# A change to a kernel

A Trainium2 kernel in raw Bass. Each change is traced through the code before it is run; then its result is given, and at the end why.

## The inputs

From the reference program:

~~~python
D_MODEL = 1024
BATCH = 1
SEQ = 512
DEPTH = 2
HEAD_DIM = 64
NSA_HEADS = 8
NSA_KV_HEADS = 2
NSA_GROUP = NSA_HEADS // NSA_KV_HEADS
SB_HEADS = 8
CMP_BLOCK = 32
CMP_STRIDE = 16
SLC_BLOCK = 64
SLC_TOPK = 16
WINDOW = 512
WIN_QBLOCK = 128
SLC_QCHUNK = 64
SB_QBLOCK = 128
D_FF = 2816
CONV_WIDTH = 3
ROPE_THETA = 10000.0
RMS_EPS = 1e-6
NEG_INF = -1e30
FORCE_BONUS = 1e4
NSA_WIDTH = NSA_HEADS * HEAD_DIM
KV_WIDTH = NSA_KV_HEADS * HEAD_DIM
SB_WIDTH = SB_HEADS * HEAD_DIM
IN_SPLITS = (NSA_WIDTH, 6 * KV_WIDTH, 3 * NSA_HEADS, 3 * SB_WIDTH, 2 * D_MODEL)
IN_WIDTH = sum(IN_SPLITS)
DEPTH_2 = 1
NA_HEADS = 8
NA_WIDTH = NA_HEADS * HEAD_DIM
NA_ROWS = 8
NA_COLS = 16
GRID_W = 64
DIL_PAIRS = ((128, 1), (512, 4), (2048, 16))
NB_GROUPS = len(DIL_PAIRS)
NB_HEADS_PER_GROUP = 4
NB_HEADS = NB_GROUPS * NB_HEADS_PER_GROUP
NB_WIDTH = NB_HEADS * HEAD_DIM
ALIBI_MAX_EXP = 8.0
LOCAL_QBLOCK = 64
N_IN = 3 * NA_WIDTH + 3 * NB_WIDTH + 2 * D_MODEL
NORM_EPS = 1e-6
def setup_inputs(seed=0):
    out = dict(first_inputs(seed))
    for name, value in second_inputs(seed + 1).items():
        if name != "x":
            out[name + "_2"] = value
    return out
def setup_inputs(seed=0):
    import zlib
    import numpy as np
    out = dict(_drawn_inputs(seed))
    spreads = {}
    factors = {'ck_pe': 28.492,
     'ck_b1': 48.519,
     'cv_pe': 4.859,
     'cv_b1': 7.888,
     'conv_b': 4.051,
     'g_post_ffn': 3.237,
     'ffn1_pre_g_2': 3.345,
     'ffn1_post_g_2': 4.931,
     'na_rpb_2': 2.773,
     'mix_post_g_2': 2.782,
     'ffn2_pre_g_2': 3.945,
     'ffn2_post_g_2': 5.8}
    for name, (base, spread) in spreads.items():
        noise = np.random.default_rng([zlib.crc32(name.encode()), seed]).standard_normal(out[name].shape)
        drawn = base * np.exp(spread * noise) if base else spread * noise
        out[name] = jnp.asarray(drawn.astype(out[name].dtype))
    for name, factor in factors.items():
        out[name] = (out[name] * factor).astype(out[name].dtype)
    return out
~~~

## The kernel

This version passes the check below. Parts that the changes do not touch are left out, as marked.

~~~python
import concourse.bass as bass
from concourse import mybir
from contextlib import ExitStack
import numpy as np
P = 128
T = 512
D = 1024
KT = D // P
TT = T // P
HD = 64
FF = 2816
FT = FF // P
FH = FT // 2
DEPTH = 2
NCMP = 31
CMPL = 32
EPS = 1e-6
NEG = -1e30
FAR = 1e32
QSCALE = HD ** -0.5
NBH = 12
SLOPES = [float(np.exp2(np.float32(-8.0 * (h + 1.0) / NBH))) for h in range(NBH)]
UL = 66
VL = UL // 2
UNITS = DEPTH * UL + 103
# ... lines 26 to 31 stand in the diff
    for name, n in parts:
        cols[name] = (at, n)
        at += n
    return cols, at
CONST_COLS, CONST_N = _columns((("ident", P), ("invfreq", 1), ("sinsign", 1), ("unused", 30), ("unused_tri", P), ("causal", P), ("strictneg", P),
                                ("cmpadd", TT * NCMP), ("cmpmul", TT * NCMP), ("unused_end", 8)))
CONST_FIRST = P + 2
CONST2_COLS, CONST2_N = _columns((("dist0", 3 * P), ("dist1", P), ("dist2", P), ("namask", 3 * 32), ("sel", 2 * P), ("unused", 32)))
ORDER = (1, 4, 4)
BAND = 48
TOEP = 16 * BAND
WIN = 2 * P
NA_KIND, NA_COL, NA_V = (0, 1, 1, 2), (0, 8, 24, 32), ((0, 1), (4, 5), (5, 6), (2, 3))
V_COL = (0, 16, 32, 48, 8, 24, 40)
BAND_KEY, BAND_V = (0, 64, 192, 256), ((0, 1), (4, 5), (5, 6), (2, 3))
CH = D // 512
OUT_PARTS = ((0, 4), (4, 8))
DOWN_PARTS = ((0, 4), (4, 8), (8, 12), (12, 15), (15, 18), (18, 22))
XG = 3
XH = 2
VG = 2 * P + 24
VG_PARTS = ((0, 4), (4, 8))
VN = 4 * VG
PIECE = 256
CONVN = DEPTH * 4 * 2 * FT
TABLE_DMAS = DEPTH * (4 + 2 * 3)
TWO_PI = 2 * np.pi
TURN_PARTS = (6.28125, 0.0019340515136718750, 2 * np.pi - 6.28125 - 0.0019340515136718750)
ROUND = 1.5 * 2.0 ** 23
PI_IN = 3.1415925
def shape_constants():
    c, c2 = np.zeros((P, CONST_N), np.float32), np.zeros((P, CONST2_N), np.float32)
    def put(name, a):
        to, (at, n) = (c, CONST_COLS[name]) if name in CONST_COLS else (c2, CONST2_COLS[name])
        to[:a.shape[0], at:at + n] = a
    r = np.arange(P)
    put("ident", np.eye(P))
# ... lines 69 to 76 left out
    ok = (np.arange(NCMP) * 16 + CMPL - 1)[None, None, :] <= tok
# ... lines 78 to 93 left out
def build(nc, A, consts, consts2, toep, out):
# ... lines 95 to 99 left out
    with ctx:
# ... lines 101 to 110 left out
        zeros_bf = keep("zeros_bf", [P, P], bf16)
# ... lines 112 to 120 left out
        whi = keep("whi", [P, 2, 2048], f32r)
        with ExitStack() as same:
            wlo_sum = same.enter_context(nc.sbuf_tensor("wlo_sum", [P, 2, 2048], f32))
        wlo = keep("wlo", [P, 2, 2048], f32r)
# ... lines 125 to 131 left out
        ident = C("ident")
# ... lines 133 to 141 left out
        hh = keep("hh", [P, KT, T], f32r)
        with Region() as r:
            gp_d = r.get("gp_d", [P, D])
        hl = keep("hl", [P, KT, T], f32r)
        with Region() as r:
# ... lines 147 to 149 left out
            peT = r.get("peT", [P, DEPTH * 2, CMPL])
            cb1 = r.get("cb1", [P, DEPTH])
# ... lines 152 to 160 left out
            with Region() as q:
# ... lines 162 to 165 left out
                crows = q.get("crows", [88, 4, P])
                perows = q.get("perows", [CMPL, DEPTH * 2, P])
                gq_s = q.get("gq_s", [P, D])
                xg_s = q.get("xg_s", [P, XG, D])
            with Region() as q:
                onhi = q.get("onhi", [P, 4, T], f32r)
                onlo = q.get("onlo", [P, 4, T], f32r)
                with Region() as n:
# ... lines 174 to 183 left out
                    with Region() as m:
                        kvA = m.get("kvA", [P, 2, T])
                        kvB = m.get("kvB", [P, 2, T])
                        w1 = m.get("w1", [P, 2, CMPL, HD])
# ... lines 188 to 256 left out
                    av = n.get("av", [P, 7, 8 * HD])
                    with Region() as m:
                        bstat = m.get("bstat", [P, 3, 48])
                        lse = m.get("lse", [P, 48])
                        m.get("gap_dil", [P, 320])
                        with Region() as k:
                            dtab0 = k.get("dtab0", [P, 4, 3 * P])
                            dtab = k.get("dtab", [P, 8, P])
                            bP = k.get("bP", [P, 3, 2, WIN])
                            bPT = k.get("bPT", [P, 2, 2, WIN])
                        with Region() as k:
                            lseT = k.get("lseT", [4, 3, T])
                            alp = k.get("alp", [4, 3, T])
                            mz = k.get("mz", [4, 2, T])
                    with Region() as m:
                        avT = m.get("avT", [P, 4, T])
                        aP = m.get("aP", [P, 3, 2, WIN])
                        aPT = m.get("aPT", [P, 2, 2, WIN])
                        namask_bf = m.get("namask_bf", [P, 3, 32], bf16)
                        astat = m.get("astat", [P, 3, 32])
                with Region() as n:
                    y2hi = n.get("y2hi", [P, KT, T], f32r)
                    y2lo = n.get("y2lo", [P, KT, T], f32r)
                    ga2 = n.get("ga2", [P, T])
                    gb2 = n.get("gb2", [P, T])
        def C2(name):
            at, n = CONST2_COLS[name]
            return cst2[:, at:at + n]
        pair = [ctx.enter_context(nc.psum_tensor(f"pair{i}", [P, 2, 512], f32)) for i in range(4)]
        bank = [pair[i // 2][:, i % 2, :] for i in range(8)]
        YSUM = bank[6]
        x_in = [sem(f"x_in{i}") for i in range(TT)]
        w_loaded = [sem("w_loaded0"), sem("w_loaded1")]
        hi_ready = sem("hi_ready")
        lo_ready = sem("lo_ready")
# ... lines 292 to 298 stand in the diff
            cmp_hid cmp_act cmp_out cmp_ready cs_done cs_masked cs_exp cs_probs
            nsa_scores nsa_max nsa_exp nsa_scaled nsa_transposed nsa_copied nsa_pv nsa_ohi nsa_ofree
            sqk_act sqk_dve z_done sig_done scanned w_ready w_turned w_copied spv_done so_lo
            gates_set y_set y2_hi y_ready
            aff_done conv_done gelu_done act_mul act_hi_done act_ready
            bv_turned bv_act bv_dve aqk_act aqk_dve av_turned av_act av_dve tab_in namask_set na_scores na_biased na_exp na_scaled na_transposed na_copied na_pv na_ohi na_ofree
            bqk_act bqk_dve dtab_set dil_scores dil_biased dil_exp dil_scaled dil_transposed dil_copied dil_pv ob_copied ln_done lse_ready lseT_done lseT_ready mx_ready aexp_done
            hs_copied hs_set hs_hi hs_ready ws_set ws_hi raw_lo prod_done s1_done s2_done c22_done c_done silu_done mul_done a2_hi
            alpha_ready alpha_b alpha_used ob_hi ob_ready out_st""".split():
            SEMS[name] = sem(name)
        S = type("Named", (), SEMS)
        NSA_GROUPS = [((0, 0, 0), (0, 2, P)), ((0, 1, 0), (1, 1, 2 * P)), ((0, 3, 0),), ((1, 0, 0), (1, 2, P)), ((1, 3, 0),)]
        NSA = [step for t in range(4) for step in [(t, None)] + [(t, parts) for parts in NSA_GROUPS]]
        NG = 1 + len(NSA_GROUPS)
        NSA_SCORES = [k for k, step in enumerate(NSA) if step[1] is not None]
        NSA_FIRST = [sum(len(NSA[k][1]) for k in NSA_SCORES[:a]) for a in range(len(NSA_SCORES))]
        def nsa_parts(a):
            return [(m, b, i, at, (i + 1) * P, 2 * (NSA_FIRST[a] + m)) for m, (b, i, at) in enumerate(NSA[NSA_SCORES[a]][1])]
        NSA_AT = {k: a for a, k in enumerate(NSA_SCORES)}
        NK, NA_ = len(NSA), len(NSA_SCORES)
        SB_V_BEFORE = ((0,), (2, 3), (4,), (5,), (6, 7), ())
        SBN = 4 * TT
        sR = (sR0, sR1)
        SB_TILES = ((0, 1, 2, 3), (3, 2, 1, 0), (3, 2, 1, 0), (3, 2, 1, 0))
        SB_FIRST = {0: (0, 1), 2: (2,), 5: (3, 4), 7: (5,), 9: (6, 7), 12: (8,), 13: (9, 10)}
        def sb_step(n):
            i = SB_TILES[n // TT][n % TT]
            return n // TT, i, (i + 1) * P
        DIL = [(0, t, i, (i,)) for t in range(2) for i in range(TT)] + [(g, t, 2 * u, (2 * u, 2 * u + 1)) for g in (1, 2) for t in range(2) for u in range(2)]
        ND, DIL_END = len(DIL), (4, 8, 10, 12, 14, 16)
        DIL_KIND = [(0, 0), (0, 1), (0, 2), (1, 0), (1, 1), (1, 2), (2, 2), (2, 0), (2, 1)]
        DIL_UNITS = [(DEPTH * VL + u // 2, u % 2) for u in range(34, 43)]
        NA_UNITS = [(DEPTH * VL + u // 2, u % 2) for u in range(43, 49)]
        def scores_of(a):
# ... lines 333 to 349 left out
        def pair_unit(u0, i, q):
            return DEPTH * VL + i + (u0 + PLAIN + q) // 2, (u0 + q) % 2
# ... lines 352 to 361 left out
        def _(sp):
# ... lines 363 to 385 left out
            def row(g):
                return g.rearrange("(o d) -> o d", o=1).broadcast_to([P, D])
            def half_row(g):
                return g.rearrange("(o d) -> o d", o=1)[:, 512:D].broadcast_to([P, 512])
# ... lines 390 to 393 left out
            def down(v, s0, W, gp, gq_to=None, gq=None, gp1_to=None):
                n = len(DOWN_PARTS)
                for j in range(2 * n):
                    vv, s = at_unit(v, s0, j)
                    unit(vv, s, rows(W, j // n, DOWN_PARTS[j % n], s))
                    if j == 2:
                        sp.wait_ge(tile_done, 4 * v + 2 * s0)
                        sp.dma_start(gp_d[:, :], row(gp)).then_inc(S.gp_in, 16)
                if gq is not None:
                    sp.wait_ge(tile_done, 4 * v + 2 * s0 + 2 * (n + 2))
                    sp.dma_start(gq_to[:, :], row(gq)).then_inc(S.gq_in, 16)
                    sp.dma_start(gp1_to[:, :], half_row(gp)).then_inc(S.gp1_in, 16)
# ... lines 406 to 409 left out
            for i in range(TT):
                sp.dma_start(x[:, i, :], A["x"][0, i * P:(i + 1) * P, :]).then_inc(x_in[i], 16)
                if i == 0:
                    sp.dma_start(cst[:, 0:CONST_FIRST], consts[:, 0:CONST_FIRST]).then_inc(S.const_in, 16)
            unit(0, 0, wide(w_in[0], 0, 0))
            for l in range(DEPTH):
                for kv, name in enumerate(("ck", "cv")):
                    for d in range(2):
                        sp.dma_start(perows[:, 2 * l + kv, d * HD:(d + 1) * HD], A[name + "_pe"][l]).then_inc(S.table_in, 16)
                    sp.dma_start(cb1[kv * HD:(kv + 1) * HD, l:l + 1], A[name + "_b1"][l].rearrange("(p o) -> p o", o=1)).then_inc(S.table_in, 16)
                for c, name, k in ((2 * l, "conv_w", 0), (2 * l, "conv_w", 1), (2 * l + 1, "conv_w", 2), (2 * l + 1, "conv_b", None)):
                    src = A[name][l] if k is None else A[name][l, k]
                    r0 = 0 if (k == 0 or k == 2) else 44
                    sp.dma_start(crows[r0:r0 + 44, c, :], src.rearrange("(k p) -> k p", p=P)).then_inc(S.table_in, 16)
            sp.dma_start(cst[:, CONST_FIRST:], consts[:, CONST_FIRST:]).then_inc(S.const_rest, 16)
            for l in range(DEPTH):
# ... lines 426 to 433 left out
                sp.wait_ge(S.h_ready, 16 * l + 8)
# ... lines 435 to 448 left out
                sp.dma_start(gp_o[:, :], row(A["g_post_mix"][l])).then_inc(S.gp_in, 16)
                sp.dma_start(gq_o[:, :], row(A["g_pre_ffn"][l])).then_inc(S.gq_in, 16)
# ... lines 451 to 453 left out
                down(v0 + 27, 0, A["w_down"][l], A["g_post_ffn"][l], gq_d,
                     A["g_pre_mix"][l + 1] if l + 1 < DEPTH else A["ffn1_pre_g_2"][0], gp1_d)
            v2 = DEPTH * VL
# ... lines 457 to 471 left out
            for u, (v, s) in enumerate(DIL_UNITS):
                g, c = DIL_KIND[u]
                unit(v, s, wide(W, 1536 + 768 * c + 256 * g, s))
                if u == 1:
                    sp.wait_ge(tile_done, 2 * (DEPTH * UL + 34))
                    sp.dma_start(cst2[:, :], consts2).then_inc(S.const2_in, 16)
                    sp.wait_ge(S.toep_filled, 16)
# ... lines 479 to 486 left out
            sp.wait_ge(tile_done, 2 * (DEPTH * UL + 65))
            sp.dma_start(gp_2[:, :], row(A["mix_post_g_2"][0])).then_inc(S.gp_in, 16)
            sp.dma_start(gq_2[:, :], row(A["ffn2_pre_g_2"][0])).then_inc(S.gq_in, 16)
            paired(69, A["ffn2_w_gate_2"][0], A["ffn2_w_up_2"][0])
            down(v2 + 45, 1, A["ffn2_w_down_2"][0], A["ffn2_post_g_2"][0])
            for i in range(TT):
                sp.wait_ge(S.x_ready, 4 * (2 * DEPTH + 2) + i + 1)
# ... lines 494 to 496 left out
        def _(pool):
            pool.memset(warm[:, 0:1], 0.0).then_inc(lo_ready, 2)
            def rest(v, s):
                pool.wait_ge(hi_ready, 2 * v + s + 1)
                pool.tensor_tensor(wlo[:, s, :], raw[:, s, :], whi[:, s, :].bitcast(f32), ALU.subtract).then_inc(lo_ready, 1)
            def rest_in_pieces(u):
                v, s = u // 2, u % 2
                pool.wait_ge(hi_ready, u + 1)
                for c in range(0, 2048, PIECE):
                    o = pool.tensor_tensor(wlo[:, s, c:c + PIECE], raw[:, s, c:c + PIECE], whi[:, s, c:c + PIECE].bitcast(f32), ALU.subtract)
                o.then_inc(lo_ready, 1)
            def rest_piece(u, n):
                s, c = u % 2, n * PIECE
                if n == 0:
                    pool.wait_ge(hi_ready, u + 1)
                o = pool.tensor_tensor(wlo[:, s, c:c + PIECE], raw[:, s, c:c + PIECE], whi[:, s, c:c + PIECE].bitcast(f32), ALU.subtract)
                if c + PIECE == 2048:
                    o.then_inc(lo_ready, 1)
            def valued_rest(u):
                s = u % 2
                pool.wait_ge(hi_ready, u + 1)
                pool.tensor_tensor(wlo[:, s, 0:VN], raw[:, s, 0:VN], whi[:, s, 0:VN].bitcast(f32), ALU.subtract).then_inc(lo_ready, 1)
# ... lines 519 to 548 left out
            def sums_rest(u0, g):
                with pool.Fori(0, PAIRS) as i:
                    for q in range(2):
# ... lines 552 to 558 left out
                        pool.tensor_tensor(block_a(wlo, s, 1, 0), block_a(wlo_sum, s, 1, 0), block_a(whi, s, 1, 0).bitcast(f32),
                                           ALU.subtract).then_inc(lo_ready, 1)
            def spare_rest(u, to):
                hi, lo = to
                pool.wait_ge(hi_ready, u + 1)
                pool.tensor_tensor(lo, raw[:, u % 2, :], hi.bitcast(f32), ALU.subtract).then_inc(lo_ready, 1)
            u2 = DEPTH * UL
            ends = [(32, X_O, Y_O), (UL, X_D, Y_D), (UL + 32, X_O, Y_O), (u2, X_D, Y_D), (u2 + 34, X_F, Y_F), (u2 + 69, X_2, Y_2), (UNITS, X_F, Y_F)]
            first_rest()
            for m, (end, x_spare, y_spare) in enumerate(ends):
# ... lines 569 to 576 left out
                elif m == 5:
# ... lines 578 to 590 left out
        def _(act):
            def upper(v, s, first=False):
                act.wait_ge(w_loaded[s], 32 * (v + 1))
                if not first:
                    act.wait_ge(tile_done, 4 * v + 2 * s - 2)
                act.activation(whi[:, s, :], raw[:, s, :], ACT.Copy).then_inc(hi_ready, 1)
            def upper_quarter(v, s, c):
                if c == 0:
                    act.wait_ge(w_loaded[s], 32 * (v + 1))
                    act.wait_ge(tile_done, 4 * v + 2 * s - 2)
                o = act.activation(whi[:, s, c * 512:c * 512 + 512], raw[:, s, c * 512:c * 512 + 512], ACT.Copy)
                if c == 3:
                    o.then_inc(hi_ready, 1)
            def valued_upper(v, s):
                act.wait_ge(w_loaded[s], 32 * (v + 1))
                act.wait_ge(tile_done, 4 * v + 2 * s - 2)
                act.activation(whi[:, s, 0:VN], raw[:, s, 0:VN], ACT.Copy).then_inc(hi_ready, 1)
            def tile(v, s, mt):
                act.wait_ge(tile_done, 4 * v + 2 * s + mt + 1)
# ... lines 610 to 612 left out
            def token_done(v, s, b, c, i):
                if i < TT - 1:
                    act.wait_ge(S.tok_done, 6 * b + 3 * c + i + 1)
                else:
                    act.wait_ge(tile_done, 4 * v + 2 * s + 2)
# ... lines 618 to 637 left out
            def pre_upper(m, i, s0):
                for h in range(2):
                    act.wait_ge(S.turned, 8 * m + 2 * i + h + 1)
                    act.activation(hh[:, 4 * h:4 * h + 4, i * P:(i + 1) * P],
                                   bank[4 * h + held(s0, i)][:, :].rearrange("p (k c) -> p k c", k=4), ACT.Copy).then_inc(S.hh_ready, 1)
            def spare_upper(u, done, to):
                act.wait_ge(w_loaded[u % 2], 32 * (u // 2 + 1))
                act.wait_ge(tile_done, 2 * done)
                act.activation(to[0], raw[:, u % 2, :], ACT.Copy).then_inc(hi_ready, 1)
            def next_upper(u, done):
                act.wait_ge(w_loaded[u % 2], 32 * (u // 2 + 1))
                act.wait_ge(tile_done, 2 * done)
                act.activation(whi[:, u % 2, :], raw[:, u % 2, :], ACT.Copy).then_inc(hi_ready, 1)
# ... lines 651 to 702 left out
            act.dma_start(posi[:, :], A["positions"].broadcast_to([P, T])).then_inc(S.pos_in, 16)
            act.dma_start(gq_s[:, :], A["g_pre_mix"][0].rearrange("(o d) -> o d", o=1).broadcast_to([P, D])).then_inc(S.gq_in, 16)
            act.preload_act_table_set("natural_log_exp_and_others")
            act.wait_ge(S.zeros_set, 1)
# ... lines 707 to 716 left out
            act.wait_ge(S.tables_t, 1)
            act.activation(peT[:, :, :], bank[4][:, 0:4 * CMPL].rearrange("p (a c) -> p a c", a=4), ACT.Copy)
# ... lines 719 to 723 left out
            act.dma_start(bass.AP(tensor=toep.tensor, offset=0, ap=[[TOEP, 120], [TOEP // 2, 2], [1, TOEP // 2]]),
                          acc[0:120, 0:TOEP // 2].rearrange("p (o c) -> p o c", o=1).broadcast_to([120, 2, TOEP // 2])).then_inc(S.toep_zero, 16)
            with act.Fori(0, DEPTH) as l:
# ... lines 727 to 801 left out
                for k in range(NK):
# ... lines 803 to 808 left out
                    elif k > 0:
# ... lines 810 to 868 left out
            act.wait_ge(S.toep_zero, 16)
            act.dma_start(bass.AP(tensor=toep.tensor, offset=1, ap=[[TOEP, 120], [BAND + 1, 16], [1, 31]]),
                          bass.AP(tensor=A["na_rpb_2"].tensor, offset=0, ap=[[31, 120], [0, 16], [1, 31]])).then_inc(S.toep_filled, 16)
            v2 = DEPTH * VL
            zero = lambda c: 0
            def paired(u0, g):
                N0 = PU * g
                def raw_upper(i, q):
                    v, s = pair_unit(u0, i, q)
                    act.wait_ge(w_loaded[s], 32 * (v + 1))
                    act.wait_ge(tile_done, 4 * v + 2 * s - 2)
                    act.activation(by_k(whi[:, s, :])[:, :, 0:P], by_k(raw[:, s, :])[:, :, 0:P], ACT.Copy)
                    act.activation(block_a(whi, s, 1, 1), block_a(raw, s, 1, 1), ACT.Copy).then_inc(hi_ready, 1)
                def sums_upper(i, q, late):
                    s = (u0 + q) % 2
                    act.wait_ge(S.ws_set, 2 * (N0 + 2 * i + q) + 1 + late)
                    if late:
                        act.activation(wsum[q][0][:, 2], wsum_f[q][:, 2], ACT.Copy)
                        o = act.activation(block_a(whi, s, 1, 0), block_a(wlo_sum, s, 1, 0), ACT.Copy)
# ... lines 888 to 903 left out
                def input_upper(n):
# ... lines 905 to 909 left out
                    for i in range(2 * (n % 2)):
                        b = held(s0, i + 2) if n == 1 else 4 + held(s0, i)
                        to = hsum[:, 0, 0, :, i * P:(i + 1) * P] if n == 1 else hh[:, 0:4, (i + 2) * P:(i + 3) * P]
# ... lines 913 to 918 left out
                act.wait_ge(S.h_ready, 8 * (4 + 2 * g) + 8)
# ... lines 920 to 937 left out
                act.wait_ge(tile_done, 2 * (DEPTH * UL + u0 + PLAIN))
# ... lines 939 to 970 left out
            by_tokens(v2 + 11, 0, len(DOWN_PARTS), 2 * DEPTH, X_F, Y_F)
# ... lines 972 to 984 left out
            for u in range(9):
# ... lines 986 to 1003 left out
                if u == 0:
                    act.wait_ge(S.const2_in, 16)
# ... lines 1006 to 1100 left out
            with act.Fori(0, KT) as m:
                merge(v2 + 24 + m, 1, y2hi[:, bass.ds(m, 1)].rearrange("p o t -> p (o t)"), (ga2, gb2), 8 * DEPTH + m)
            by_tokens(v2 + 32, 1, len(OUT_PARTS), 2 * DEPTH + 1, X_2, Y_2)
            paired(69, 1)
            by_tokens(v2 + 45, 1, len(DOWN_PARTS), 2 * DEPTH + 2, X_F, Y_F, last=True)
        @block.vector
        def _(dve):
            def tile(v, s, mt):
                dve.drain()
                dve.wait_ge(tile_done, 4 * v + 2 * s + mt + 1)
            def lower(m, tiles, s0):
                for h, i in tiles:
                    dve.wait_ge(S.hh_ready, 8 * m + 2 * i + h + 1)
                    dve.tensor_tensor(hl[:, 4 * h:4 * h + 4, i * P:(i + 1) * P], bank[4 * h + held(s0, i)][:, :].rearrange("p (k c) -> p k c", k=4),
                                      hh[:, 4 * h:4 * h + 4, i * P:(i + 1) * P].bitcast(f32), ALU.subtract).then_inc(S.h_ready, 1)
            def by_tokens(s0, n, b, gp, scale=1.0, xg=None, gq=None, gp1=None, gp1_n=0):
                def gained(c, i):
                    dve.wait_ge((S.sq0_done, S.sq1_done)[c], 4 * b + i + 1)
                    if c == 1 and i == 0 and gp1 is not None:
                        dve.wait_ge(S.gp1_in, 16 * gp1_n)
# ... lines 1121 to 1130 left out
                dve.wait_ge(S.gp_in, 16 * (b + 1))
# ... lines 1132 to 1137 left out
                        gained(1, i)
                        dve.drain()
                        added(i)
                    return
                def scaled(i):
                    dve.drain()
                    if i == 0:
                        dve.wait_ge(S.gq_in, 16 * (m + 1))
                    dve.wait_ge(S.root2_done, 4 * m + i + 1)
                    if i >= XH:
                        dve.wait_ge(S.turned, 8 * m + 2 * (i - XH) + 2)
                    for h in range(CH):
                        cols = slice(h * 512, (h + 1) * 512)
                        dve.scalar_tensor_tensor(xg[:, i % XH, cols], x[:, i, cols], root2[:, i:i + 1], gq[:, cols], ALU.mult, ALU.mult).then_inc(S.xg_ready, 1)
                def updated(i):
                    gained(1, i)
                    dve.drain()
                    added(i)
                updated(0)
                scaled(0)
                updated(1)
                scaled(1)
                updated(2)
                lower(m, ((0, 0), (0, 1), (1, 0), (1, 1)), s0)
                updated(3)
                scaled(2)
                scaled(3)
                lower(m, ((0, 2), (0, 3), (1, 2), (1, 3)), s0)
            def merged(v, s, yn, hi, lo, gab, first=None):
                for b, (vv, ss) in enumerate(((v, s), (v + s, 1 - s))):
                    tile(vv, ss, 1)
                    dve.wait_ge(S.gates_set, 2 * yn + b + 1)
                    at = first if first is not None and b == 0 else 2 * ss + 1
                    dve.tensor_tensor(tmp[:, b], bank[at][:, :], gab[b][:, :], ALU.mult).then_inc(dve_read, 1)
                dve.drain()
# ... lines 1173 to 1184 stand in the diff
            dve.tensor_copy(trr[:, :], posi[:, :])
            dve.drain()
            dve.tensor_scalar(ang[:, :], trr[:, :], C("invfreq"), None, ALU.mult)
            dve.drain()
            def rounded(turn):
                dve.tensor_scalar(trn[:, :], ang[:, :], 1.0 / TWO_PI, turn, ALU.mult, ALU.add)
                dve.drain()
                dve.tensor_scalar(trn[:, :], trn[:, :], ROUND, None, ALU.add)
                dve.drain()
                dve.tensor_scalar(trn[:, :], trn[:, :], ROUND, None, ALU.subtract)
            def reduced(dst, add):
                src = ang
                for part in TURN_PARTS:
                    dve.drain()
                    dve.scalar_tensor_tensor(dst[:, :], trn[:, :], -part, src[:, :], ALU.mult, ALU.add)
                    src = dst
                dve.drain()
                if add:
                    dve.tensor_scalar(dst[:, :], dst[:, :], add, None, ALU.add)
                    dve.drain()
                dve.tensor_scalar(dst[:, :], dst[:, :], PI_IN, -PI_IN, ALU.min, ALU.max).then_inc(S.ang_ready, 1)
            rounded(0.0)
            def first_scaled(i):
                dve.wait_ge(S.root2_done, i + 1)
                if i >= XG:
                    dve.wait_ge(S.turned, 2 * (i - XG) + 2)
                for h in range(CH):
                    cols = slice(h * 512, (h + 1) * 512)
                    dve.scalar_tensor_tensor(xg_s[:, i % XG, cols], x[:, i, cols], root2[:, i:i + 1], gq_s[:, cols], ALU.mult, ALU.mult).then_inc(S.xg_ready, 1)
            dve.wait_ge(S.gq_in, 16)
            first_scaled(0)
            first_scaled(1)
            first_scaled(2)
            lower(0, ((0, 0), (1, 0)), 0)
            first_scaled(3)
# ... lines 1220 to 1224 left out
            dve.wait_ge(S.const_rest, 16)
# ... lines 1226 to 1231 left out
            with dve.Fori(0, DEPTH) as l:
# ... lines 1233 to 1252 left out
                def with_pe(dst, src, kv, first):
                    pe_row = peT[:, bass.ds(2 * l + kv, 1), first:first + 16].broadcast_to([P, CMPL, 16])
# ... lines 1255 to 1278 left out
                madd = C("cmpadd").rearrange("p (o i c) -> p o i c", o=1, i=TT).broadcast_to([P, 4, TT, NCMP])
                mmul = C("cmpmul").rearrange("p (o i c) -> p o i c", o=1, i=TT).broadcast_to([P, 8, TT, NCMP])
# ... lines 1281 to 1286 left out
                def over(k):
                    return cstat[:, k].rearrange("p (s o) -> p s o", o=1).broadcast_to([P, 32, NCMP])
# ... lines 1289 to 1348 left out
                def sb_scan(n):
# ... lines 1350 to 1353 left out
                    elif n == 1:
# ... lines 1355 to 1400 left out
            v2 = DEPTH * VL
            zero = lambda c: 0
            def paired(u0, g):
# ... lines 1404 to 1428 left out
                def raw_lower(i, q):
                    v, s = pair_unit(u0, i, q)
                    dve.wait_ge(hi_ready, 2 * v + s + 1)
                    dve.tensor_tensor(by_k(wlo[:, s, :])[:, :, 0:P], by_k(raw[:, s, :])[:, :, 0:P], by_k(whi[:, s, :])[:, :, 0:P].bitcast(f32), ALU.subtract)
                    dve.tensor_tensor(block_a(wlo, s, 1, 1), block_a(raw, s, 1, 1), block_a(whi, s, 1, 1).bitcast(f32), ALU.subtract).then_inc(S.raw_lo, 1)
# ... lines 1434 to 1462 left out
                def late(i, q, h):
                    n = N0 + 2 * i + q
                    part = quarters(u0, q)[h][:, 1 - h, 0:256]
                    if h:
                        v, s = pair_unit(u0, i, q)
                        dve.wait_ge(tile_done, 4 * v + 2 * s + 2)
# ... lines 1469 to 1477 left out
                dve.tensor_tensor(first_block, hh[:, 0:4, 0:256].bitcast(f32), hl[:, 0:4, 0:256].bitcast(f32), ALU.add)
# ... lines 1479 to 1515 left out
                for i in range(2):
                    o = dve.tensor_tensor(hl[:, 0:4, (i + 2) * P:(i + 3) * P], turned(1, i), hh[:, 0:4, (i + 2) * P:(i + 3) * P].bitcast(f32), ALU.subtract)
# ... lines 1518 to 1560 left out
            by_tokens(0, 12, 2 * DEPTH, gp_d, 0.5, xg_f, gq_f, gp1_f, DEPTH + 1)
# ... lines 1562 to 1576 left out
            def dil_scale(a):
# ... lines 1578 to 1582 left out
                by = dil_cols(2, g, t, tiles).rearrange("p h (i o) -> p h i o", o=1).broadcast_to([P, 2, len(tiles), WIN // len(tiles)])
# ... lines 1584 to 1642 left out
            for u, (v, s) in enumerate(NA_UNITS):
# ... lines 1644 to 1690 left out
                if u == 4:
                    dve.wait_ge(S.const2_in, 16)
# ... lines 1693 to 1705 left out
            with dve.Fori(0, KT) as m:
                merged(v2 + 24 + m, 1, 8 * DEPTH + m, y2hi[:, bass.ds(m, 1)].rearrange("p o t -> p (o t)"),
                       y2lo[:, bass.ds(m, 1)].rearrange("p o t -> p (o t)"), (ga2, gb2))
            by_tokens(1, 4, 2 * DEPTH + 1, gp_2, 1.0, xg_2, gq_2)
            paired(69, 1)
            by_tokens(1, 12, 2 * DEPTH + 2, gp_d, 0.5)
        @block.tensor
        def _(pe):
            wh = [whi[:, s, :] for s in range(2)]
            wl = [wlo[:, s, :] for s in range(2)]
            def opened(v, s):
                pe.wait_ge(lo_ready, 2 * v + s + 3)
                pe.wait_ge(dve_read, 2 * v + s + 1)
# ... lines 1719 to 1725 left out
            def dense(v, s, inp, nk, width, tiles, ready=None):
                opened(v, s)
                if ready is not None:
                    for j, (k, ki) in enumerate(tiles[0][1]):
                        ready(ki)
                        for b, _, c0 in tiles:
                            wt = [w[s][:, k * width + c0:k * width + c0 + P] for w in (wh, wl)]
                            o = three(bank[b][:, :], wt, [inp[0][:, ki], inp[1][:, ki]], j == 0, j == nk - 1)
                            if j == nk - 1:
                                o.then_inc(tile_done, 1)
                    return
                for b, ks, c0 in tiles:
# ... lines 1738 to 1740 left out
                    o.then_inc(tile_done, 1)
            H = (hh, hl)
            def two_tiles(v, s, inp=H, ready=None):
                ks = [(k, k) for k in range(KT)]
                dense(v, s, inp, KT, 256, [(2 * s, ks, 0), (2 * s + 1, ks, P)], ready)
            def gated(v, s, src, nk, ready=None):
                opened(v, s)
                for b, at, inp, n in ((2 * s, 0, H, KT), (2 * s + 1, KT, src, nk)):
# ... lines 1749 to 1753 left out
                    o.then_inc(tile_done, 1)
            def tokens_major(v, s, n, c0, outs):
                for i in range(TT):
                    b, at = outs(i)
                    for k in range(KT):
                        inp = [t[:, k, i * P:(i + 1) * P] for t in H]
# ... lines 1760 to 1762 left out
            def v_tiles(v, s):
                opened(v, s)
                for i, o in tokens_major(v, s, 256, 0, lambda i: (2 * s + i // 2, (i % 2) * 256)):
                    if i % 2 == 1:
                        o.then_inc(tile_done, 1)
            def h_tiles(m):
                def ready(k):
                    if k % 4 == 0:
                        pe.wait_ge(S.h_ready, 8 * m + 7 + k // 4)
                return ready
            def by_tokens(v, s0, parts, b, inp, ready, spares, xg=None):
                n = len(parts)
                for j in range(2 * n - 2):
                    c, (k0, k1) = j // n, parts[j % n]
                    vv, s = at_unit(v, s0, j)
                    opened(vv, s)
                    if c == 0:
                        ready(k1 - 1)
                    for i in range(TT):
# ... lines 1782 to 1787 left out
                        if i == TT - 1:
                            o.then_inc(tile_done, 2)
                        elif j % n == n - 1:
                            o.then_inc(S.tok_done, 1)
                for i in range(TT):
                    if i == 3 and xg is not None:
                        turn(b + 1, xg, s0, 0)
                    for j in range(2):
                        if i == 0:
                            opened(*at_unit(v, s0, 2 * n - 2 + j))
# ... lines 1798 to 1802 left out
                            o = three(bank[4 + held(s0, i)][:, :], wt, [t[:, k, i * P:(i + 1) * P] for t in inp],
                                      k == 0, k == parts[-1][1] - 1, swap=True)
                    if i < TT - 1:
                        o.then_inc(S.tok_done, 1)
                    else:
                        o.then_inc(tile_done, 4)
            def turn(m, xg, s0, i):
                for h in range(CH):
                    pe.wait_ge(S.xg_ready, 8 * m + 2 * i + h + 1)
                    for k in range(4):
                        at = h * 512 + k * P
                        o = pe.transpose(bank[4 * h + held(s0, i)][:, k * P:(k + 1) * P], xg[:, i % XH, at:at + P], ident)
                    o.then_inc(S.turned, 1)
            def first_in_halves(v, s, m, xg):
                opened(v, s)
                for q in range(2):
                    at = slice(256 * q, 256 * q + 256)
                    def product(w, t, k, c, start=False, stop=False):
                        return pe.matmul(bank[2 * s + c][:, at], w[s][:, k * 256 + c * P:k * 256 + c * P + P], t[:, k, at], start=start, stop=stop)
                    for g in range(2):
                        pe.wait_ge(S.hh_ready, 8 * m + 4 * q + 3 + g)
                        if q == 0 and g == 0:
                            pe.wait_ge(S.h_ready, 8 * m + 2)
                        for k in range(4 * g, 4 * g + 4):
                            if q == 0 and k == 6:
                                turn(m, xg, s, 2)
                            for c in range(2):
                                product(wh, hh, k, c, k == 0)
                                product(wl, hh, k, c)
                        pe.wait_ge(S.h_ready, 8 * m + 4 * q + 2 + 2 * g)
                        for c in range(2):
                            for k in range(4 * g, 4 * g + 4):
                                o = product(wh, hl, k, c, False, k == KT - 1)
                            if q == 1 and g == 1:
# ... lines 1837 to 1842 stand in the diff
                return lambda k: pe.wait_ge(S.act_ready, done + k + 2)
# ... lines 1844 to 1849 stand in the diff
                    pe.wait_ge(S.xg_ready, 2 * i + h + 1)
                    for k in range(4):
# ... lines 1852 to 1870 stand in the diff
                two_tiles(v0 + 1, 0)
                two_tiles(v0 + 1, 1)
                for s, (k0, k1) in enumerate(VG_PARTS):
                    opened(v0 + 2, s)
                    for i in range(TT):
                        for k in range(k0, k1):
                            wt = [w[s][:, (k - k0) * VG:(k - k0 + 1) * VG] for w in (wh, wl)]
                            o = three(pair[2 + i // 2][:, i % 2, 0:VG], wt, [t[:, k, i * P:(i + 1) * P] for t in H], k == 0, k == KT - 1, swap=True)
                    o.then_inc(tile_done, 2)
                two_tiles(v0 + 3, 0)
                pe.wait_ge(S.kvAB_ready, l + 1)
                pe.wait_ge(S.cmp_in, 96 * (l + 1))
                pe.wait_ge(S.gate_ready, l + 1)
                pe.wait_ge(S.v_ready_dve, l + 1)
                for p in range(CMPL):
                    for g in range(2):
                        rows = slice(g * HD, (g + 1) * HD)
                        for kv in range(2):
                            src = (kvA if p < 16 else kvB)[rows, kv].rearrange("p (n c) -> p n c", c=16)
                            src = src[:, 0:NCMP, p] if p < 16 else src[:, 1:NCMP + 1, p - 16]
                            o = pe.matmul(bank[6 + g][kv * HD:(kv + 1) * HD, 0:NCMP], w1[rows, kv, p, :], src,
                                          start=p == 0, stop=p == CMPL - 1)
                o.then_inc(S.cmp_hid, 1)
                all_k = [(k, k) for k in range(KT)]
                dense(v0 + 3, 1, H, KT, 256, [(2, all_k, 0)])
                pe.wait_ge(S.cmp_act, l + 1)
                dense(v0 + 3, 1, H, KT, 256, [(3, all_k, P)])
                for g in range(2):
                    pe.matmul(bank[4][g * HD:(g + 1) * HD, 0:NCMP], w2[0:HD, :], hid[0:HD, g * NCMP:(g + 1) * NCMP], start=True, stop=True)
                for g in range(2):
                    o = pe.matmul(bank[4][0:NCMP, 64 + g * HD:128 + g * HD], hid[HD:P, g * NCMP:(g + 1) * NCMP], w2[HD:P, :], start=True, stop=True)
                o.then_inc(S.cmp_out, 1)
                two_tiles(v0 + 4, 0)
                def nsa_q(h, i):
# ... lines 1905 to 1925 left out
                dense(v0 + 4, 1, H, KT, 256, [(2, all_k, 0)])
# ... lines 1927 to 1929 left out
                dense(v0 + 4, 1, H, KT, 256, [(3, all_k, P)])
                def sb_v(t, j):
                    s, i = t // 2, 2 * (t % 2) + j // 4
                    if j == 0 and t % 2 == 0:
                        opened(v0 + 5, s)
                    if j == 0 and t > 0:
                        pe.wait_ge((S.sqk_dve, S.sqk_act)[t % 2], 6 * l + 5 + (t - 1) // 2)
                    for k in range(2 * (j % 4), 2 * (j % 4) + 2):
                        wt = [w[s][:, k * 256:k * 256 + 256] for w in (wh, wl)]
                        o = three(bank[7][:, (i % 2) * 256:(i % 2) * 256 + 256], wt, [x_[:, k, i * P:(i + 1) * P] for x_ in H], k == 0, k == KT - 1, swap=True)
                    if j == 7:
                        o.then_inc(tile_done, 1)
                def nsa_transpose(k):
# ... lines 1943 to 1945 left out
                    if parts is None:
                        pe.wait_ge(S.cs_probs, l + 1)
                        for hf in range(2):
                            for i in range(TT):
                                o = pe.transpose(pair[2][0:NCMP, hf, i * P:(i + 1) * P], cs[:, (2 * t + hf) * TT + i, :], ident)
                    else:
                        a = NSA_AT[k]
                        pe.wait_ge(S.nsa_scaled, NA_ * l + a + 1)
                        for hf in range(2):
                            for j in range(TT):
                                o = pe.transpose(pair[2][:, hf, j * P:(j + 1) * P], nP[:, a % 3, hf, j * P:(j + 1) * P], ident)
# ... lines 1957 to 1974 left out
                def z_scores(n):
# ... lines 1976 to 1978 left out
                    elif n == 0:
# ... lines 1980 to 2007 left out
                def sb_transpose(n):
# ... lines 2009 to 2014 left out
                    for hf in range(2):
                        for j in range(i + 1):
                            o = pe.transpose(pair[2][:, hf, j * P:(j + 1) * P], sB[:, n % 3, hf, j * P:(j + 1) * P], ident)
# ... lines 2018 to 2034 left out
                def first_gated(c):
                    if c == 0:
                        opened(v0 + 6, 0)
# ... lines 2038 to 2041 left out
                    inp, k, last = (H, c, KT - 1) if c < KT else ((onhi, onlo), c - KT, 3)
                    wt = [w[0][:, c * P:(c + 1) * P] for w in (wh, wl)]
                    o = three(bank[7][:, :], wt, [inp[0][:, k], inp[1][:, k]], k == 0, k == last)
                    if k == last:
                        o.then_inc(tile_done, 1)
# ... lines 2047 to 2066 left out
                two_tiles(v0 + 16, 1)
                with pe.Fori(0, FH - 1) as i:
                    for s in range(2):
                        two_tiles(v0 + 17 + i, s)
                by_tokens(v0 + 27, 0, DOWN_PARTS, 2 * l + 1, (a1hi, a1lo), act_tiles(FT * l), (X_D, Y_D), xg_d)
            v2 = DEPTH * VL
            zero = lambda c: 0
            def paired(u0, m, g, xg):
# ... lines 2075 to 2080 left out
                def weights(s, m_, k0):
                    return [lambda k, w=w: w[:, s, (4 * k0 + k) * 256 + m_ * P:(4 * k0 + k) * 256 + (m_ + 1) * P] for w in (whi, wlo)]
                def weight_sum(q, j):
                    return [lambda k, a=a: wsum[q][a][:, j, k * P:(k + 1) * P] for a in range(2)]
                def inputs(k0, j):
                    return [lambda k, t=t: t[:, 4 * k0 + k, j * 256:(j + 1) * 256] for t in H]
# ... lines 2087 to 2090 left out
                for q in range(1, PLAIN):
# ... lines 2092 to 2095 left out
                    dense(v2 + (u0 + q) // 2, (u0 + q) % 2, H, KT, 256, [(plain_bank(u0, q, c), all_k, c * P) for c in range(2)])
                def seven(i, q, first=False):
# ... lines 2098 to 2100 left out
                    opened(v, s)
# ... lines 2102 to 2118 left out
                    product(C_, weights(s, 1, 1), inputs(0, 1), False).then_inc(tile_done, 2)
# ... lines 2120 to 2126 left out
            by_tokens(v2 + 11, 0, DOWN_PARTS, 2 * DEPTH, (a2hi, a2lo), act_tiles(FT * DEPTH), (X_F, Y_F), xg_f)
# ... lines 2128 to 2142 left out
            def turned_band(g):
# ... lines 2144 to 2148 left out
                for i in range(TT):
                    for f in range(2):
                        at = (i % 2) * 256 + f * P
                        o = pe.transpose(bank[6 + i // 2][:, at:at + P], bvT[:, g - 1, f, i * P:(i + 1) * P], ident)
                o.then_inc(S.bv_turned, 1)
            both_k = [(k, k) for k in range(KT)]
            for u, (v, s) in enumerate(DIL_UNITS):
                if u == 0:
                    first_in_halves(v, s, 5, xg_f)
                elif u == 2:
                    v_tiles(v, s)
                else:
                    dense(v, s, H, KT, 256, [(2 * s, both_k, 0)])
# ... lines 2162 to 2165 left out
                    dense(v, s, H, KT, 256, [(2 * s + 1, both_k, P)])
            def dil_transpose(a):
# ... lines 2168 to 2170 left out
                for hf in range(2):
                    for b in range(2):
                        at = hf * WIN + b * P
                        o = pe.transpose(bank[4 + a % 2][:, at:at + P], bP[:, a % 3, hf, b * P:(b + 1) * P], ident)
# ... lines 2175 to 2191 left out
            def first_na_tile(k0, k1):
                v, s = NA_UNITS[0]
                if k0 == 0:
                    opened(v, s)
                    pe.wait_ge(S.dil_biased, ND - 1)
                for k in range(k0, k1):
                    wt = [w[s][:, k * 256:k * 256 + P] for w in (wh, wl)]
                    o = three(bank[2 * s][:, :], wt, [hh[:, k], hl[:, k]], k == 0, k == KT - 1)
                if k1 == KT:
                    o.then_inc(tile_done, 1)
# ... lines 2202 to 2221 left out
            def na_score(a):
# ... lines 2223 to 2228 left out
                for hf in range(2):
                    mask = namask_bf[:, NA_KIND[i]].rearrange("p (c o) -> p c o", o=1).broadcast_to([P, 32, 8])
                    o = pe.matmul(scores_of(a)[:, hf, 0:WIN].rearrange("p (c r) -> p c r", r=8), ident_bf[:, :], mask, start=False, stop=True)
                o.then_inc(S.na_scores, 1)
            def turned_values(j):
                if j >= 2:
                    pe.wait_ge((S.av_act, S.av_dve)[j % 2], j // 2)
                for f in range(4):
                    o = pe.transpose(bank[6 + j % 2][:, f * P:(f + 1) * P], avT[:, f, 8 * V_COL[j]:8 * V_COL[j] + P], ident)
# ... lines 2238 to 2240 left out
            for u, (v, s) in enumerate(NA_UNITS):
                if u > 0:
                    dense(v, s, H, KT, 256, [(2 * s, ks, 0)])
                if u == 3:
                    pe.wait_ge(S.const2_in, 16)
# ... lines 2246 to 2265 left out
                dense(v, s, H, KT, 256, [(2 * s + 1, ks, P)])
                if u == 0:
# ... lines 2268 to 2270 left out
                    for g in range(3):
                        for i in range(TT):
                            o = pe.transpose(bank[4 + g][0:4, i * P:(i + 1) * P],
                                             lse[:, 16 * g:16 * g + 16].rearrange("p (h i) -> p i h", i=TT)[:, i], ident)
# ... lines 2275 to 2283 left out
            def na_transpose(a):
# ... lines 2285 to 2287 left out
                for hf in range(2):
                    for b in range(2):
                        at = hf * WIN + b * P
                        o = pe.transpose(bank[4 + a % 2][:, at:at + P], aP[:, a % 3, hf, b * P:(b + 1) * P], ident)
# ... lines 2292 to 2326 left out
            by_tokens(v2 + 32, 1, OUT_PARTS, 2 * DEPTH + 1, (y2hi, y2lo), y_tiles(8 * DEPTH), (X_2, Y_2), xg_2)
            paired(69, 6, 1, xg_2)
            by_tokens(v2 + 45, 1, DOWN_PARTS, 2 * DEPTH + 2, (a2hi, a2lo), act_tiles(FT * (DEPTH + 1)), (X_F, Y_F))
# ... lines 2330 to 2343 left out
~~~

## The check

Each version is built for the chip and then run in the instruction-level simulator with its race detector on. The run must end, and the outputs must be finite and agree with the reference within bounds. A version can fail by a data race, a semaphore race, a deadlock, NaN or inf, wrong values, a read of memory that it has not written, or a refusal by the build. The simulator fills memory that was never written with NaN and refuses most reads of bytes that still belong to an earlier tile.

## Change 1, to the kernel above

~~~diff
--- before.py
+++ after.py
@@ -26,6 +26,7 @@
 TAB_DMAS = 64
 PLAIN = 4
 PAIRS = (FT - PLAIN) // 2
+WARM = 16
 PU = 2 * PAIRS
 def _columns(parts):
     cols, at = {}, 0
@@ -292,7 +293,7 @@
         tile_done = sem("tile_done")
         dve_read = sem("dve_read")
         SEMS = {}
-        for name in """const_in const_rest const2_in table_in pos_in gp_in gp1_in gq_in zeros_set toep_zero toep_filled
+        for name in """const_in const_rest const2_in table_in pos_in gp_in gp1_in gq_in zeros_set zeros_bf_set toep_zero toep_filled
             tables_t tables_copied ang_ready sin_done tables_ready
             tok_done sq0_done sq1_done half_set root1_done root2_done x_ready xg_ready turned hh_ready h_ready
             rs_ready rope_done k_exchanged cmp_in kvAB_ready v_ready v_ready_dve gate_ready
@@ -1173,12 +1174,12 @@
                 dve.tensor_tensor(YSUM[:, :], tmp[:, 0], tmp[:, 1], ALU.add).then_inc(S.y_set, 1)
                 dve.wait_ge(S.y2_hi, yn + 1)
                 dve.tensor_tensor(lo, YSUM[:, :], hi.bitcast(f32), ALU.subtract).then_inc(S.y_ready, 1)
+            dve.memset(zeros_bf[:, :], 0.0).then_inc(S.zeros_bf_set, 1)
             dve.memset(eps[:, :], EPS)
             dve.memset(acc[:, :], 0.0).then_inc(S.zeros_set, 1)
             dve.memset(warm[:, 1:2], 0.0).then_inc(dve_read, 2)
             dve.memset(warm[:, 2:3], 0.0).then_inc(S.y_set, 1)
             dve.memset(warm[:, 3:4], 0.0).then_inc(S.act_ready, 1)
-            dve.memset(zeros_bf[:, :], 0.0)
             dve.wait_ge(S.const_in, 16)
             dve.tensor_copy(ident_bf[:, :], ident)
             dve.wait_ge(S.pos_in, 16)
@@ -1837,6 +1838,21 @@
                                 o.then_inc(tile_done, 1)
                     if q == 0:
                         turn(m, xg, s, 3)
+            def first_by_halves_of_values():
+                for w, t, n in ((whi, hh, 0), (whi, hl, 1), (wlo, hh, 2)):
+                    if n == 0:
+                        pe.wait_ge(hi_ready, 1)
+                        pe.wait_ge(S.hh_ready, 2 * TT)
+                        pe.wait_ge(S.h_ready, 4)
+                    elif n == 1:
+                        pe.wait_ge(S.h_ready, 2 * TT)
+                    else:
+                        opened(0, 0)
+                    for c in range(2):
+                        for k in range(KT):
+                            o = pe.matmul(bank[c][:, :], w[:, 0, k * 256 + c * P:k * 256 + c * P + P], t[:, k], start=n == 0 and k == 0, stop=n == 2 and k == KT - 1)
+                        if n == 2:
+                            o.then_inc(tile_done, 1)
             def y_tiles(n):
                 return lambda k: pe.wait_ge(S.y_ready, n + k + 1)
             def act_tiles(done):
@@ -1844,6 +1860,10 @@
             def add_zeros(b, start):
                 return pe.matmul(bank[b][:, :].rearrange("p (a c) -> p a c", a=TT), zeros_bf[:, :],
                                  ident_bf[:, :].rearrange("p (o c) -> p o c", o=1).broadcast_to([P, TT, P]), start=start, stop=not start)
+            pe.wait_ge(S.zeros_bf_set, 1)
+            for n in range(WARM):
+                pe.matmul(bank[7][:, :].rearrange("p (a c) -> p a c", a=TT), zeros_bf[:, :],
+                          zeros_bf[:, :].rearrange("p (o c) -> p o c", o=1).broadcast_to([P, TT, P]), start=True, stop=True)
             pe.wait_ge(S.const_in, 16)
             for i in range(TT):
                 for h in range(CH):
@@ -1852,19 +1872,18 @@
                         at = h * 512 + k * P
                         o = pe.transpose(bank[4 * h + held(0, i)][:, k * P:(k + 1) * P], xg_s[:, i % XG, at:at + P], ident)
                     o.then_inc(S.turned, 1)
-            pe.wait_ge(S.const_rest, 16)
-            pe.wait_ge(S.table_in, 16 * TABLE_DMAS)
-            pe.wait_ge(S.h_ready, 4)
-            for a in range(2 * DEPTH):
-                pe.transpose(bank[4][:, a * CMPL:(a + 1) * CMPL], perows[:, a, :], ident[0:CMPL, 0:CMPL])
-            for c in range(4):
-                o = pe.transpose(bank[5][:, 88 * c:88 * (c + 1)], crows[:, c, :], ident[0:88, 0:88])
-            o.then_inc(S.tables_t, 1)
             for l in range(DEPTH):
                 v0 = l * VL
                 base = lambda c, l=l: l * c
                 if l == 0:
-                    two_tiles(v0, 0, H, h_tiles(0))
+                    first_by_halves_of_values()
+                    pe.wait_ge(S.const_rest, 16)
+                    pe.wait_ge(S.table_in, 16 * TABLE_DMAS)
+                    for a in range(2 * DEPTH):
+                        pe.transpose(bank[4][:, a * CMPL:(a + 1) * CMPL], perows[:, a, :], ident[0:CMPL, 0:CMPL])
+                    for c in range(4):
+                        o = pe.transpose(bank[5][:, 88 * c:88 * (c + 1)], crows[:, c, :], ident[0:88, 0:88])
+                    o.then_inc(S.tables_t, 1)
                 else:
                     first_in_halves(v0, 0, 2 * l, xg_d)
                 two_tiles(v0, 1)
~~~

### Trace

1. The diff, hunk by hunk.
 - `WARM = 16`: a new constant.
 - `zeros_bf_set`: one new semaphore.
 - Vector: the memset of `zeros_bf` moves first and increments `zeros_bf_set`.
 - Tensor: `first_by_halves_of_values` is new. It touches banks 0 and 1, `whi`, `wlo`, `hh`, `hl`, `hi_ready`, `hh_ready`, `h_ready` and `tile_done`, and through `opened(0, 0)` also `lo_ready` and `dve_read`.
 - Tensor: 16 matmuls of zeros into bank 7, before the `const_in` wait.
 - Tensor: the table transposes (banks 4 and 5, from `perows` and `crows`, then `tables_t`) move from before unit (0,0) to after it. Their `h_ready >= 4` wait is dropped, and `two_tiles(v0, 0, H, h_tiles(0))` is replaced.

2. New semaphore. The name list now holds about 130 names, with roughly ten single ones beside it. Of the 256 on the core some are reserved, and there is still room. The name is in the list before `S` is made, so `S.zeros_bf_set` resolves.

3. Warm matmuls. The stationary operand is `zeros_bf[:, :]`, [128,128] bf16. The moving operand is [128,4,128] by broadcast, so 512 columns. The output is bank 7 as [128,4,128] f32, 2 KiB, exactly one bank. Are the bytes written? `dve.memset(zeros_bf[:, :], 0.0).then_inc(S.zeros_bf_set, 1)` precedes `pe.wait_ge(S.zeros_bf_set, 1)`, and the increment sits on the memset itself. One increment meets a wait for 1. Vector does this memset before any wait printed in its start-up, so no cycle forms.

4. Bank 7 afterwards. The next writers are Tensor transposes into `bank[4 * h + held(0, i)]`, on the same engine. The Trainium skill's PSUM page says matmuls start and complete in program order and PSUM writes land in issue order. A transpose is a matmul in transpose mode. Readers of bank 7 wait for `turned`, which follows all 16 trips, n=0, 8 and 15 alike. No warm-up value survives, because the transposes cover all 512 columns (k = 0..3, 128 each).

5. The moved memset. `ident_bf` is another buffer and its copy still follows `const_in`. Later users in `add_zeros` find `zeros_bf` written earlier than before. `zeros_set`, `dve_read` += 2, `y_set` and `act_ready` keep their counts.

6. New first unit, pass n=0. Waits: `hi_ready >= 1`, `hh_ready >= 8`, `h_ready >= 4`. `pre_upper` increments `hh_ready` once per half and token: 4 tokens × 2 = 8, so all of `hh` is written. `whi[:, 0]` is covered by `hi_ready`. Trips for c=0: k=0 reads columns 0..127 with start; k=7 reads 1792..1919. For c=1: 128..255 up to 1920..2047. This is the 256-wide layout `two_tiles` used.

7. Are banks 0 and 1 free when pass 0 starts? They held turned tokens. `first_in_halves` with s=0 writes `bank[2 * s + c]`, banks 0 and 1, after h-half 0 of tokens 0 and 1 is lowered, while tokens 2 and 3 are still turned. So held(0,0) and held(0,1) are 0 and 1. Scalar's reads of those banks are covered by `hh_ready >= 8`. Vector's `lower(0, ((0, 0), (1, 0)), 0)` gives `h_ready` 1 and 2, and the next two increments stand in left-out lines. The old table transposes used the same `h_ready >= 4` to free banks 4 and 5, the other halves of the same two tokens. That fits 3 and 4 being token 1, and the count closes.

8. Pass n=1 waits `h_ready >= 8`: all of `hl` is written and every turned bank has been read. Pass n=2 calls `opened(0, 0)`: `lo_ready >= 3` (2 from the `warm` memset, 1 from the rest of unit 0) and `dve_read >= 1` (2 from the memset). `wlo` is read only here. `dve_read` guards earlier readers of the banks, and before unit 0 the only ones are those of step 7.

9. Accumulation. Start is set at n=0, k=0 in each bank; stop at n=2, k=7. The zero region is per bank, so c=1's start leaves bank 0 alone. Each bank receives 8 × 3 products: whi·hh, whi·hl, wlo·hh. These are the three that `first_in_halves` forms. `tile_done` becomes 1 after bank 0 and 2 after bank 1, the order readers expect. Only fp32 rounding order moves.

10. Table transposes, new place. Banks 4 and 5 were last read under `h_ready` 8, already waited for, so dropping `h_ready >= 4` costs nothing. `const_rest` and `table_in` waits still stand before them. Pass 0 needs neither: `ident` lies in the first 130 columns, under `const_in`.

11. Does `tables_t` now close a cycle? Tensor reaches it only after `hi_ready` 1, `hh_ready` 8, `h_ready` 8 and `lo_ready` 3. Scalar waits `act.wait_ge(S.tables_t, 1)` after ten left-out lines and before five more. If `upper(0, 0, first=True)` or the last `pre_upper` stood after that wait, both engines would stop. The deciding lines are left out. What shows: all eight turns were already ahead of the tables on Tensor, and unit 0's DMA is issued on SP before the table DMAs. Both favour Scalar having its first upper and the `hh` parts ahead of `tables_t`. Vector's last lowers likewise lie in left-out lines, with room in the five before `dve.wait_ge(S.const_rest, 16)`.

12. Scalar and Tensor on `tile_done`. `upper(0,1)` would wait for 0 and `upper(1,0)` for 2. `tile_done` reaches 2 before the tables, so this adds no cycle. SP issues table DMAs after `unit(0, 0, ...)` with no printed wait between, so `table_in` fills.

13. Aliasing: `crows` and `perows` share space with the following region (`onlo`). Formerly `tile_done >= 1` implied that the transposes had read them; now it does not. Can a writer come in early? Scalar passes `tables_t` before its `Fori`, so its loop writes follow. Vector's table wait is in left-out lines before its loop. SP's loads sit after `sp.wait_ge(S.h_ready, 16 * l + 8)`, a wait that never implied the transposes, old or new. Whatever else guards them is left out. If it passes through Scalar's loop (`hi_ready` of unit (1,0)), it still holds. No printed line shows an early writer.

14. Banks 4 and 5 after the tables: the next printed writer is unit v0+2 through `pair[2]`, after `opened(2, 0)`, `lo_ready >= 7` and `dve_read >= 5`. Its upper part comes from Scalar after the `peT` copy, so Scalar's read is ordered. `dve_read` 5 needs three tile reads; those in Vector's loop follow its start-up.

15. Weighing. Every printed count, bank and operand closes. Two risks remain, both in left-out lines: a `tables_t` cycle with Scalar or Vector, first in rank, and an early overwrite of `crows` or `perows`, second. The riskiest new access is pass 0's write into banks 0 and 1 before `opened`, closed by `pe.wait_ge(S.hh_ready, 2 * TT)` with `pe.wait_ge(S.h_ready, 4)`. The forecast is that the version passes, with a start-up deadlock the likeliest failure.

Verdict before the run: it passes the check (chance of passing: 74 in 100).

### Result

The version passed the check.

## Why change 1 passed

A near version failed with a data race:

~~~text
PsumBankConflict: PSUM bank conflict (core 0): PE WRITE(pair0) and the earlier DVE READ(pair0) both use PSUM bank 1, partitions 0-31, and nothing orders them: the earlier instruction is DVE instruction #23 and engine PE is only synchronized with DVE instructions through #22.
Prior Instruction I-3965 : DVE TensorTensor wait:S[hh_ready]>=3 out=[dt.float32r@hl_set+128:[[4096, 128], [512, 4], [1, 128]]] in=[dt.float32@pair0_set+512:[[1024, 128], [1, 512]], dt.float32@hh_set+128:[[4096, 128], [512, 4], [1, 128]]] op=AluOpType.subtract  update:S[h_ready]++1
[cut]
~~~

From that version to this one:

~~~diff
--- before.py
+++ after.py
@@ -1844,4 +1844,5 @@
                         pe.wait_ge(hi_ready, 1)
                         pe.wait_ge(S.hh_ready, 2 * TT)
+                        pe.wait_ge(S.h_ready, 4)
                     elif n == 1:
                         pe.wait_ge(S.h_ready, 2 * TT)
~~~

The weakest place is the first pass, which writes banks 0 and 1 before `opened(0, 0)`. `pe.wait_ge(S.hh_ready, 2 * TT)` orders only Scalar's reads of the turned tokens. Vector reads the same banks in `lower`, where `h_ready` is incremented. The printed `lower(0, ((0, 0), (1, 0)), 0)` covers token 0 only; `first_scaled(3)` follows it, and token 1 is lowered later, in left-out lines.

The near version's message names that read. Vector #23 waits for `hh_ready>=3` (2*1+0+1, so half 0 of token 1), writes `hl_set+128` and reads `pair0_set+512`, which is bank 1. Tensor was synchronized with Vector only through #22, likely `first_scaled(3)`, which it knows from `xg_ready` reaching 8. Nothing ordered the c=1 write after #23. The missing line was `pe.wait_ge(S.h_ready, 4)`.

In the old order the table block's `pe.wait_ge(S.h_ready, 4)` stood before `two_tiles`. The change moved that block behind the unit and kept the wait inside the new function. Four increments cover both halves of tokens 0 and 1, if the hidden lowers follow token order; the pass agrees with that.

The rule is the checker's, from the message: a bank and quadrant (here bank 1, partitions 0-31) written by one engine needs an ordering after another engine's read of it. The Trainium skill's PSUM page states the same hazard for a bank and quadrant.

On a chip. No chip run of this version is shown, and a pass in the simulator leaves that open.

The trace in hindsight. The forecast was right. Step 7 decided it: it asked who still read banks 0 and 1 and closed it with `h_ready >= 4`, taking increments 3 and 4 for token 1 by inference from left-out lines and the old table wait. The message places the bank 1 read in token 1, half 0. Recounted: `opened(2, 0)` needs 7 and 5, as step 14 says. Steps 11 and 13, and the Scalar order in step 14, rested on left-out lines. The pass settles in simulation the `tables_t` cycle of step 11, and it reported no early overwrite of `crows` or `perows` from step 13.

To carry over. When a block holding waits is moved behind other work on the same engine, list which later PSUM writes relied on those waits. Check each bank against every engine that reads it, since Scalar's count does not cover Vector's read.
